# A change to a kernel

A Trainium2 kernel in Tile. Each change is traced through the code before it is run; then its result is given, and at the end why.

## The inputs

From the reference program:

~~~python
D_MODEL = 1024
BATCH = 1
SEQ = 256
DEPTH = 2
N_HEADS = 8
N_KV_HEADS = 2
HEAD_DIM = 64
ATTN_WIDTH = N_HEADS * HEAD_DIM
KV_WIDTH = N_KV_HEADS * HEAD_DIM
WINDOW = 128
ROT_DIM = HEAD_DIM // 4
ROPE_THETA = 500000.0
HGRN_HEADS = 4
HGRN_HEAD_DIM = 128
HGRN_WIDTH = HGRN_HEADS * HGRN_HEAD_DIM
CHUNK = 64
NORM_EPS = 1e-6
MASK_VALUE = -1e30
SPLITS = (ATTN_WIDTH, KV_WIDTH, KV_WIDTH, ATTN_WIDTH,
          HGRN_WIDTH, HGRN_WIDTH, HGRN_WIDTH, HGRN_WIDTH,
          D_MODEL, D_MODEL)
IN_WIDTH = 2 * ATTN_WIDTH + 2 * KV_WIDTH + 4 * HGRN_WIDTH + 2 * D_MODEL
N_MIXERS = 2
N_A = (DEPTH + 1) // 2
N_B = DEPTH // 2
A_HEADS = 16
A_QK_DIM = 64
A_V_DIM = 64
A_KV_RANK = 256
IDX_HEADS = 8
IDX_DIM = 64
TOPK_MAX = 256
A_SPLITS = [A_HEADS * A_QK_DIM,
            A_HEADS * A_QK_DIM + A_KV_RANK,
            A_HEADS * A_QK_DIM + A_KV_RANK + IDX_HEADS * IDX_DIM,
            A_HEADS * A_QK_DIM + A_KV_RANK + IDX_HEADS * IDX_DIM + IDX_DIM]
B_HEADS = 8
def setup_inputs(seed=0):
    out = dict(first_inputs(seed))
    for name, value in second_inputs(seed + 1).items():
        if name != "x":
            out[name + "_2"] = value
    return out
def setup_inputs(seed=0):
    import zlib
    import numpy as np
    out = dict(_drawn_inputs(seed))
    spreads = {}
    factors = {'norm_w': 3.656,
     'attn_sinks': 8.0,
     'hgrn_norm_w': 5.477,
     'lb_logits': 8.0,
     'ada_b_2': 3.616,
     'a_kv_norm_2': 8.0,
     'b_subln_2': 8.0}
    for name, (base, spread) in spreads.items():
        noise = np.random.default_rng([zlib.crc32(name.encode()), seed]).standard_normal(out[name].shape)
        drawn = base * np.exp(spread * noise) if base else spread * noise
        out[name] = __import__('jax').numpy.asarray(drawn.astype(out[name].dtype))
    for name, factor in factors.items():
        out[name] = (out[name] * factor).astype(out[name].dtype)
    return out
~~~

## The kernel

This version passes the check below. Parts that the changes do not touch are left out, as marked.

~~~python
import bisect
import math
from contextlib import ExitStack
import numpy as np
import concourse.bass as bass
import concourse.tile as tile
from concourse import mybir
from concourse._compat import with_exitstack
F32 = mybir.dt.float32
F32R = mybir.dt.float32r
I32 = mybir.dt.int32
AF = mybir.ActivationFunctionType
ALU = mybir.AluOpType
AX = mybir.AxisListType
P = 128
T = 256
D = 1024
KD = D // P
DEPTH = 2
NEG = -1e30
HOLD = 130.0
GAP = 10000.0
HOLDERS = ("V", "S")
LEAD = 300
CYCLIC = ("raw", "hi", "lo")
SLOTS = {"raw": 3, "hi": 5, "lo": 5, "s4": 20, "tmp": 4, "s2": 9, "s1": 5, "s16": 48, "bankA": 4, "bankB": 4}
TAKEN = -3e38
DN_ALPHA = (2 * DEPTH) ** 0.25
LAM_INIT = 0.8 - 0.6 * math.exp(-0.3 * 1)
LEVELS = (1, 2, 4, 8, 16, 32, 64)
C_ID = 0
C_WIN = C_ID + P
C_TRI = C_WIN + P
C_TREE = C_TRI + P
C_RST = C_TREE + 64 * len(LEVELS)
C_FREQ = C_RST + 64
C_HOT = C_FREQ + 8
C_ONE = C_HOT + 384
C_END = C_ONE + 1
# ... lines 40 to 48 left out
        lo = 2 * m * (r // m)
# ... lines 50 to 61 left out
class XT:
    def __init__(self, hi, lo):
        self.parts = hi, lo
    def at(self, part, k, s):
        t = self.parts[part]
        per = t[0].shape[1]
        return t[k // per][:, k % per, s]
    def blk(self, part, k0, n, s):
        t = self.parts[part]
        per = t[0].shape[1]
        return t[k0 // per][:, k0 % per:k0 % per + n, s]
class Logical:
    def __init__(self, plan, cls, shape, dtype, name):
        self.plan, self.cls, self.shape, self.dtype, self.name = plan, cls, tuple(shape), dtype, name
        self.seen = []
        self.users = []
        self.slot = None
        self.real = None
        self.whole = cls.startswith("bank")
        n = 1
        for s in self.shape[1:]:
            n *= s
        idx = np.arange(n).reshape(self.shape[1:])
        self.view = View(self, (0, self.shape[0]), idx, ())
class View:
    def __init__(self, root, parts, idx, steps):
        self.root, self.parts, self.idx, self.steps = root, parts, idx, steps
    @property
    def shape(self):
        return (self.parts[1] - self.parts[0],) + self.idx.shape
    def __getitem__(self, key):
        if not isinstance(key, tuple):
            key = (key,)
        p, rest = key[0], key[1:]
        a, b, _ = p.indices(self.parts[1] - self.parts[0])
        parts = (self.parts[0] + a, self.parts[0] + b)
        return View(self.root, parts, self.idx[rest] if rest else self.idx, self.steps + (("get", key),))
    def bitcast(self, dt):
        return View(self.root, self.parts, self.idx, self.steps + (("bitcast", dt),))
    def to_broadcast(self, shape):
        return View(self.root, self.parts, np.broadcast_to(self.idx, tuple(shape[1:])),
                    self.steps + (("to_broadcast", shape),))
    def rearrange(self, pattern, **sizes):
        left, right = (side.replace("(", " ( ").replace(")", " ) ").split()[1:] for side in pattern.split("->"))
        groups, cur, names = [], None, []
        for tok in left:
            if tok == "(":
                cur = []
            elif tok == ")":
                groups.append(cur)
                cur = None
            elif cur is not None:
                cur.append(tok)
            else:
                groups.append([tok])
        dims = []
        for g, size in zip(groups, self.idx.shape, strict=True):
            known = 1
            for n in g:
                known *= sizes.get(n, 1)
            for n in g:
                dims.append(sizes.get(n, size // known))
                names.append(n)
        out = self.idx.reshape(dims)
        order, merged, cur = [], [], None
        for tok in right:
            if tok == "(":
                cur = []
            elif tok == ")":
                merged.append(cur)
                cur = None
            else:
                order.append(names.index(tok))
                if cur is not None:
                    cur.append(tok)
                else:
                    merged.append([tok])
        out = out.transpose(order)
        size = dict(zip(names, dims))
        shape = []
        for g in merged:
            n = 1
            for t in g:
                n *= size[t]
            shape.append(n)
        return View(self.root, self.parts, out.reshape(shape), self.steps + (("rearrange", (pattern, sizes)),))
    def resolve(self):
        ap = self.root.real
        for kind, arg in self.steps:
            if kind == "get":
                ap = ap[arg]
            elif kind == "rearrange":
                ap = ap.rearrange(arg[0], **arg[1])
            elif kind == "raw":
                ap = arg(ap)
            else:
                ap = getattr(ap, kind)(arg)
        return ap
    def mask(self):
        flat = np.unique(self.idx)
        a, b = int(flat[0]), int(flat[-1]) + 1
        return (a, b, None if b - a == flat.size else flat)
def overlap(x, y):
    (p, m), (q, n) = x, y
    if p[0] >= q[1] or q[0] >= p[1] or m[0] >= n[1] or n[0] >= m[1]:
        return False
    if m[2] is None and n[2] is None:
        return True
    if m[2] is None:
        return bool(((n[2] >= m[0]) & (n[2] < m[1])).any())
    if n[2] is None:
        return bool(((m[2] >= n[0]) & (m[2] < n[1])).any())
    return bool(np.intersect1d(m[2], n[2], assume_unique=True).size)
def covers(x, y):
    (p, m), (q, n) = x, y
    if p[0] > q[0] or p[1] < q[1] or m[0] > n[0] or m[1] < n[1]:
        return False
    if m[2] is None:
        return True
    if n[2] is None:
        return False
    return m[2].size >= n[2].size and bool(np.isin(n[2], m[2], assume_unique=True).all())
# ... lines 184 to 186 left out
WAIT = {("S", "S"): 153.0, ("S", "V"): 142.0, ("S", "PE"): 271.0, ("S", "SP"): 80.0,
# ... lines 188 to 190 left out
class Plan:
    WINDOW, COLUMNS = 3413.333, 3060.0
    def __init__(self, slots):
        self.ops = []
        self.tiles = []
        self.slots = slots
        self.anchor = True
        self.names = {}
    def tile(self, cls, shape, dtype, name):
        n = self.names[name] = self.names.get(name, -1) + 1
        t = Logical(self, cls, shape, dtype, f"{name}_{n}")
        self.tiles.append(t)
        return t.view
# ... lines 204 to 233 left out
    def after(self, o, q):
        if q is not None and q is not o and q not in o.preds:
            o.preds.add(q)
            q.succs.append(o)
# ... lines 238 to 244 left out
        after = {}
# ... lines 246 to 259 left out
    def schedule(self, engines, table_cost=1283.0, hwdge=450.0, dma_first=1150.0):
        WINDOW, COLUMNS = self.WINDOW, self.COLUMNS
# ... lines 262 to 393 left out
    def emit(self, make):
        for o in self.order:
            for t in o.tiles:
                if t.real is None:
                    t.real = make(t)
            res = lambda v: v.resolve() if isinstance(v, View) else v
            o.call(*[res(v) for v in o.args], **{k: res(v) for k, v in o.kw.items()})
class Recorder:
    def __init__(self, plan, eng, real, cost):
        self._p, self._e, self._r, self._c = plan, eng, real, cost
# ... lines 404 to 418 left out
TABLES = {AF.Exp: "exp", AF.Sigmoid: "sigmoid", AF.Ln: "ln", AF.Sin: "sin"}
def free_size(v):
    n = 1
    for s in v.shape[1:]:
        n *= s
    return n
# ... lines 425 to 444 left out
def cost_scalar(name, args, kw):
    n = free_size(args[0])
    c = (51 if args[1].root.whole else 94) + n / 1.2
    c += 93 * ("accum_out" in kw) + 93 * sum(isinstance(kw.get(k), View) for k in ("scale", "bias"))
    return c, TABLES.get(args[2]), ""
def cost_tensor(name, args, kw):
    if name == "transpose":
        return 107.0, 256.0, "pe"
    n = free_size(args[2])
    share = args[1].shape[0] / 128.0
    if args[1].root.dtype == F32R:
        return 2 + max(n, 256) / 2.4, n * share, "pe"
    return 4 + max(4 * n, 512) / 2.4, 4 * n * share, "pe"
def cost_dma(name, args, kw):
    v = args[0] if isinstance(args[0], View) else args[1]
    run = min(x.shape[-1] for x in args if hasattr(x, "shape"))
    return free_size(v) * 4 * v.shape[0] / 360.0 * (2 if run < 128 else 1), None, "dma"
def raw_view(v, fn):
    return View(v.root, v.parts, v.idx, v.steps + (("raw", fn),))
def rows(ap, off, n, parts=P):
    return bass.AP(tensor=ap.tensor, offset=ap.offset + off, ap=[[0, parts], [1, n]])
def record(nc, plan, a, out, dbg):
    slots = plan.slots
    V = Recorder(plan, "V", nc.vector, cost_vector)
    S = Recorder(plan, "S", nc.scalar, cost_scalar)
    PE = Recorder(plan, "PE", nc.tensor, cost_tensor)
    SP = Recorder(plan, "SP", nc.sync, cost_dma)
    def fixed(shape, dt, name):
        cls = "fixed_" + name
        slots[cls] = 1
        return plan.tile(cls, shape, dt, name)
    def dram(shape, name):
        cls = "dram"
        slots[cls] = slots.get(cls, 0) + 1
        return plan.tile(cls, shape, F32, name)
    def big(name, dt=F32):
        return plan.tile("s4", [P, 1024], dt, name)
    def tmpE(name):
        return plan.tile("tmp", [P, 1024], F32, name)
    tmpW = tmpE
    def half(name, dt=F32):
        return plan.tile("s2", [P, 512], dt, name)
    def small(name, n=16, dt=F32):
        return plan.tile("s16" if n <= 16 else "s1", [P, n], dt, name)
    def bankA(name):
        return plan.tile("bankA", [P, 512], F32, name)
    def bankB(name):
        return plan.tile("bankB", [P, 512], F32, name)
    def tt(o, x, y, op):
        return V.tensor_tensor(o, x, y, op=op)
    def stt(o, x, s, y, op0, op1, **kw):
        return V.scalar_tensor_tensor(o, x, s, y, op0=op0, op1=op1, **kw)
    def ts(o, x, s1, s2_, op0, op1=None):
        if op1 is None:
            return V.tensor_scalar(o, x, s1, None, op0=op0)
        return V.tensor_scalar(o, x, s1, s2_, op0=op0, op1=op1)
    def act(o, x, f, **kw):
        return S.activation(o, x, f, **kw)
    def later_load(dst, src):
        q = plan.ops[max(0, len(plan.ops) - 1 - LEAD)]
        plan.after(SP.dma_start(dst, src), q)
    def mm(o, l, r, first, last=False):
        return PE.matmul(o, l, r, start=first, stop=last, skip_group_check=True)
    def dump(name, ap):
        if name in dbg:
            SP.dma_start(dbg[name], ap)
    MUL, ADD, SUB, MAX, MIN = ALU.mult, ALU.add, ALU.subtract, ALU.max, ALU.min
# ... lines 512 to 517 left out
    def wunit(src, k, n, name):
        raw = plan.tile("raw", [P, 2048], F32, "raw")
        rv = raw[:, :k * n].rearrange("p (k n) -> p k n", k=k)
        SP.dma_start(rv, src)
        return split(rv, k, n, name)
    def split(rv, k, n, name):
        per = 1024 // n
        outs = []
        for k0 in range(0, k, per):
            kk = min(per, k - k0)
            hi = plan.tile("hi", [P, 1024], F32R, "whi")
            lo = plan.tile("lo", [P, 1024], F32R, "wlo")
# ... lines 530 to 535 left out
    def wcols(w, nk, c0, n, name):
        wv = w.rearrange("(k p) n -> p k n", p=P)
        per = max(1, 2048 // n)
        res = []
        for k0 in range(0, nk, per):
            kk = min(per, nk - k0)
            res += wunit(wv[:, k0:k0 + kk, c0:c0 + n], kk, n, name)
            background(1)
        return res
    def mm3_tok(o, xT, k, tb, w, first, last):
        s = slice(tb * P, tb * P + P)
        mm(o, xT.at(0, k, s), w[0], first)
        mm(o, xT.at(0, k, s), w[1], False)
        mm(o, xT.at(1, k, s), w[0], False, last)
    def mm3_feat(o, wh, wl, xT, k, s, first, last):
        mm(o, wh, xT.at(0, k, s), first)
        mm(o, wh, xT.at(1, k, s), False)
        mm(o, wl, xT.at(0, k, s), False, last)
    def gemm_tok(xT, ws, n, evac):
        nk = len(ws)
        for tb in range(2):
            o = bankA("gt")
            for k in range(nk):
                mm3_tok(o[:, :n], xT, k, tb, ws[k], k == 0, k == nk - 1)
            evac(tb, o[:, :n])
    def gemm_feat(xT, ws, n, evac):
        nk = len(ws)
        for c in range(0, n // P, 2):
            o = bankA("gf").rearrange("p (c t) -> p c t", c=2)
            for cc in range(2):
                cs = slice((c + cc) * P, (c + cc + 1) * P)
                for k in range(nk):
                    mm3_feat(o[:, cc], ws[k][0][:, cs], ws[k][1][:, cs], xT, k, slice(0, T),
                             cc == 0 and k == 0, False)
            evac(c // 2, o)
    def gemm_out(w, xT, evac):
        acc = [[bankA("go") for _ in range(2)] for _ in range(2)]
        for kh in range(2):
            ws = [wunit(w.rearrange("(k p) n -> p k n", p=P)[:, 4 * kh:4 * kh + 4, 512 * ch:512 * ch + 512], 4, 512,
                        "wo") for ch in range(2)]
            background(2)
            for i in range(4):
                tb, ch = (i % 2, i // 2) if kh == 0 else (i // 2, i % 2)
                for k in range(4):
                    mm3_tok(acc[tb][ch], xT, 4 * kh + k, tb, ws[ch][k], kh == 0 and k == 0, kh == 1 and k == 3)
        for tb in range(2):
            evac(tb, acc[tb])
    def new_xT(name, nk=8):
        return XT(*([big(f"{name}{w}{i}", F32R).rearrange("p (k t) -> p k t", k=4) for i in range(nk // 4)]
                    for w in "hl"))
    def new_xT4(name):
        return new_xT(name, 4)
    def to_xT(src, xT, k0, tb, n=4, dst=None):
        o = bankB("tr").rearrange("p (k t) -> p k t", k=4)
        for j in range(n):
            PE.transpose(o[:, j], src[:, j * P:(j + 1) * P], ident)
        s = slice(tb * P, tb * P + P)
        put_xT(o[:, :n], xT, k0, n, s)
    def to_xT_affine(src, xT, k0, tb, A, B=None):
        o = bankB("tr").rearrange("p (k t) -> p k t", k=4)
        for j in range(4):
            PE.transpose(o[:, j], src[:, j * P:(j + 1) * P], ident)
        s = slice(tb * P, tb * P + P)
        hi, lo = (xT.blk(w, k0, 4, s) for w in (0, 1))
        if B is None:
            for j in range(4):
                act(hi[:, j], o[:, j], AF.Copy, scale=A[:, k0 + j:k0 + j + 1])
                stt(lo[:, j], o[:, j], A[:, k0 + j:k0 + j + 1], hi[:, j].bitcast(F32), MUL, SUB)
            return
        f = half("aff").rearrange("p (k t) -> p k t", k=4)
        for j in range(4):
            ts(f[:, j], o[:, j], A[:, k0 + j:k0 + j + 1], B[:, k0 + j:k0 + j + 1], MUL, ADD)
        act(hi, f, AF.Copy)
        tt(lo, f, hi.bitcast(F32), SUB)
    def put_xT(src, xT, k0, n, s):
        hi = xT.blk(0, k0, n, s)
        act(hi, src, AF.Copy)
        tt(xT.blk(1, k0, n, s), src, hi.bitcast(F32), SUB)
    def rsqrt(dst, ssq, n, scale, eps):
        v = small("rv", 8)[:, :n]
        y = small("ry", 8)[:, :n]
        t = small("rt", 8)[:, :n]
        b = small("rb", 8, I32)[:, :n]
        s26 = 2.0 ** 26
        ts(v, ssq, scale * s26, eps * s26, MUL, ADD)
        ts(b, v.bitcast(I32), 1, None, ALU.logical_shift_right)
        ts(y.bitcast(I32), b, -1.0, float(0xDF3759DF - 2 ** 32), MUL, ADD)
        for i, c in enumerate((3.0, 12.0, 768.0)):
            if n == 1:
                stt(t, y, v, y, MUL, MUL)
            else:
                tt(t, y, y, MUL)
                tt(t, t, v, MUL)
            stt(dst if i == 2 else y, t, c, y, SUB, MUL)
    pending = []
    def background(n):
        for _ in range(n):
            if pending:
                go = pending.pop(0)
                if go is not None:
                    go()
    def flush():
        while pending:
            background(1)
    xsrc = a["x"].rearrange("o (b p) d -> p (o b) d", p=P)
    SP.dma_start(x[:, 0], xsrc[:, 0])
    SP.dma_start(cst, a["consts"])
    SP.dma_start(x[:, 1], xsrc[:, 1])
    vec1, vec2 = half("vec1")[:, :P], half("vec2")[:, :P]
    VG, VB, VF, VC, VL, VN = 0, 32, 64, 72, 80, 88
    V.memset(vec1, 0.0)
    V.memset(vec2, 0.0)
    for r0, name, n in ((VG, "ln_g_2", 32), (VB, "ln_b_2", 32), (VF, "final_norm_w", 8), (VC, "c_2", 8),
                        (VL, "lb_logits", 8), (VN, "norm_w", 16)):
        s = a[name]
        SP.dma_start(vec1[r0:r0 + n], bass.AP(tensor=s.tensor, offset=s.offset, ap=[[P, n], [1, P]]))
    s = a["ada_b_2"]
    SP.dma_start(vec2[:96], bass.AP(tensor=s.tensor, offset=s.offset, ap=[[P, 96], [1, P]]))
    pos_i = fixed([P, 2], I32, "pos_i")
    SP.dma_start(pos_i, a["positions"].rearrange("o (b p) -> p (o b)", p=P))
    sinkr = fixed([P, 2, 8], F32, "sinkr")
    SP.dma_start(sinkr, rows(a["attn_sinks"], 0, 16).rearrange("p (l h) -> p l h", l=2))
# ... lines 658 to 682 left out
    CC = fixed([P, 2, 16], F32, "CC")
    SS = fixed([P, 2, 16], F32, "SS")
# ... lines 685 to 690 left out
    MAGIC = 1.5 * 2.0 ** 23
    for sh in (17, 6, 0):
# ... lines 693 to 703 left out
    act(hs, ang, AF.Sin, scale=0.5)
# ... lines 705 to 713 left out
    SH_T, SC_T, G_T, SH_C, SC_C, G_C = range(6)
    def ada_split(l, sp):
        accs = {}
        def unit(u):
            def go():
                raw = plan.tile("raw", [P, 2048], F32, "raw")
                rv = raw.rearrange("p (k n) -> p k n", k=2)
                wv = a["ada_w_2"][l].rearrange("(k p) n -> p k n", p=P)
                SP.dma_start(rv, wv[:, 2 * u:2 * u + 2, sp * D:(sp + 1) * D])
                if u == 0:
                    accs["a"] = big("acc")
                acc = accs["a"]
                for k in range(2):
                    kk = 2 * u + k
                    if kk == 0:
                        ts(acc, rv[:, k], sc_col[:, 0:1], None, MUL)
                    else:
                        stt(acc, rv[:, k], sc_col[:, kk:kk + 1], acc, MUL, ADD)
                if u == 3:
                    o = bankB("ad")
                    plan.anchor = False
                    for j in range(8):
                        PE.matmul(o[:, j:j + 1], acc[:, j * P:(j + 1) * P], one, start=j == 0, stop=True,
                                  skip_group_check=True)
                    plan.anchor = True
                    tt(modc[l][:, sp], o[:, :8], col2[:, l * 48 + sp * 8:l * 48 + sp * 8 + 8], ADD)
            return go
        return [unit(u) for u in range(4)]
    grow_d = [[dram([8, P], f"grow{l}{i}") for i in range(2)] for l in range(DEPTH)]
    affA = [fixed([P, 2, 8], F32, f"affA{l}") for l in range(DEPTH)]
    affB = [fixed([P, 2, 8], F32, f"affB{l}") for l in range(DEPTH)]
    def derive_aff(l, i):
        c = modc[l]
        sc, sh = (SC_T, SH_T) if i == 0 else (SC_C, SH_C)
        def go():
            if i == 0 and l == 0:
                stt(affA[l][:, i], c[:, sc], 1.0, col1[:, VF:VF + 8], ADD, MUL)
                V.tensor_copy(affB[l][:, i], c[:, sh])
                return
            n = 16 * l + 8 * i - 8 if i == 0 else 16 * l
            stt(affA[l][:, i], c[:, sc], 1.0, col1[:, VG + n:VG + n + 8], ADD, MUL)
            stt(affB[l][:, i], c[:, sc], 1.0, col1[:, VB + n:VB + n + 8], ADD, MUL)
            tt(affB[l][:, i], affB[l][:, i], c[:, sh], ADD)
        return go
    def derive_g(l, i):
        def go():
            d = small("gp1", 8)
            ts(d, modc[l][:, G_T if i == 0 else G_C], 1.0, None, ADD)
            o = bankB("dr")
            plan.anchor = False
            PE.transpose(o[:8, :P], d, ident)
            plan.anchor = True
            r = small("drow", P)
            V.tensor_copy(r[:8], o[:8, :P])
            SP.dma_start(grow_d[l][i], r[:8])
        return go
    def g_row(l, i):
        t = big("grow")
        later_load(t, raw_view(grow_d[l][i], lambda ap: bass.AP(tensor=ap.tensor, offset=ap.offset, ap=[[0, P], [1, D]])))
        return t
    def in_row(ap, off, name, n=D):
        t = big(name)
        later_load(t[:, :n], rows(ap, off, n))
        return t
    def ada(l, sps, then, spacing):
        us = [u for sp in sps for u in ada_split(l, sp)]
        for u in us:
            pending.extend([None] * spacing + [u])
        pending.extend(then)
    pending.extend([None] * 8)
    ada(0, (SC_T, SH_T), [derive_aff(0, 0)], 2)
    ada(0, (G_T,), [derive_g(0, 0)], 2)
    ada(0, (SC_C, SH_C), [derive_aff(0, 1)], 2)
    def softmax_group(banks, biases, nh, nk, den, nm, name, sink=None, pre=None):
        mx = small("mx")
        ps = []
        for j in range(2):
            s = half("sc" + name)
            sv = s[:, :nh * nk].rearrange("p (h k) -> p h k", h=nh)
            bv = banks[j][:, :nh * nk].rearrange("p (h k) -> p h k", h=nh)
            for i in range(nh):
                c = 2 * i + j
                V.tensor_tensor_reduce(sv[:, i], bv[:, i], biases(j, i), 1.0, -3.0e38, ADD, MAX, mx[:, c:c + 1])
            ps.append(sv)
        n = 2 * nh
        if sink is None:
            ts(nm[:, :n], mx[:, :n], -1.0, None, MUL)
        else:
            stt(nm[:, :n], mx[:, :n], -1.0, sink, MUL, MIN)
        for j in range(2):
            for i in range(nh):
                c = 2 * i + j
                act(ps[j][:, i], ps[j][:, i], AF.Exp, bias=nm[:, c:c + 1], accum_out=den[:, c:c + 1])
        return ps
# ... lines 808 to 823 left out
    def normed(tb):
        ssq = small("ssq", 8)
        h = tmpE("h")
        act(h, x[:, tb], AF.Square, accum_out=ssq[:, :1])
        rs = small("rs", 8)
        rsqrt(rs[:, :1], ssq[:, :1], 1, 1.0 / D, 1e-6)
        ts(h, x[:, tb], rs[:, :1], None, MUL)
        return h, rs
    def silu_tok(ws, xT, name):
        t = big(name)
        def evac(tb, o):
            d = t[:, tb * 512:(tb + 1) * 512]
            act(d, o, AF.Sigmoid)
            tt(d, d, o, MUL)
        gemm_tok(xT, ws, 512, evac)
        return t
    def first_layer(l):
# ... lines 841 to 843 left out
        xT = new_xT("hT")
        for tb in range(2):
            h, _ = normed(tb)
            for q in range(2):
                to_xT_affine(h[:, q * 512:(q + 1) * 512], xT, 4 * q, tb, col1[:, VN + 8 * l:VN + 8 * l + 8])
        vh = big("vh")
        def evac_v(tb, o):
            act(vh[:, tb * 512:(tb + 1) * 512], o, AF.Copy)
        gemm_tok(xT, wcols(w, KD, 2304, 512, "i"), 512, evac_v)
        kin, lf, qin = big("kin"), tmpW("lf"), big("qin")
        v4 = lambda t: t.rearrange("p (h t) -> p h t", h=4)
        def evac_f(c, o):
            d = slice(2 * c, 2 * c + 2)
            act(v4(lf)[:, d], o, AF.Sigmoid)
            act(v4(kin)[:, d], o, AF.Sigmoid, scale=-1.0)
            for h in range(2 * c, 2 * c + 2):
                ts(v4(lf)[:, h], v4(lf)[:, h], oml[:, l, h:h + 1], lb[:, l, h:h + 1], MUL, ADD)
                ts(v4(kin)[:, h], v4(kin)[:, h], oml[:, l, h:h + 1], None, MUL)
        gemm_feat(xT, wcols(w, KD, 1792, 512, "f"), 512, evac_f)
        def evac_q(c, o):
            d = slice(2 * c, 2 * c + 2)
            act(v4(qin)[:, d], o, AF.Sigmoid)
            tt(v4(qin)[:, d], v4(qin)[:, d], o, MUL)
        gemm_feat(xT, wcols(w, KD, 1280, 512, "q"), 512, evac_q)
        tiny = tmpE("tiny")
        BIG = 2.0 ** 80
# ... lines 870 to 881 left out
        AT = big("AT")
# ... lines 883 to 890 left out
        def pairs(t, m_):
            return t.rearrange("p (n two m) -> p n two m", two=2, m=m_)
        for li, m_ in enumerate(LEVELS):
            E = tmpE("E")
            W = tmpW("W")
# ... lines 896 to 917 left out
        E = tmpE("E")
        W = tmpW("W")
# ... lines 920 to 934 left out
        AX_ = half("AX")
# ... lines 936 to 941 left out
        for tb in range(2):
# ... lines 943 to 963 left out
        for tb in range(2):
            qkv.append(big("qkv"))
        wq = wcols(w, KD, 0, 512, "aq")
        def evac_aq(tb, o):
            act(qkv[tb][:, :512], o, AF.Copy, scale=0.125)
        gemm_tok(xT, wq, 512, evac_aq)
        def evac_kv(tb, o):
            act(qkv[tb][:, 512:768], o, AF.Copy)
# ... lines 972 to 975 left out
        for tb in range(2):
# ... lines 977 to 997 left out
        for tb in range(2):
# ... lines 999 to 1003 left out
            for p0, p1 in groups:
# ... lines 1005 to 1014 left out
                es = small("es", 8)
                tt(es[:, :2 * nh], nm[:, :2 * nh], nsink[:, hs_], SUB)
                act(es[:, :2 * nh], es[:, :2 * nh], AF.Exp)
                tt(es[:, :2 * nh], es[:, :2 * nh], den[:, :2 * nh], ADD)
                V.reciprocal(rden[:, hs_], es[:, :2 * nh])
                pT = transpose_probs(ps, nh, nk, "a")
                for c in range(2 * nh):
                    h = 2 * p0 + c
                    for kb in range(nk // P):
                        mm(o_ps[:, h * 64:(h + 1) * 64], pT[c, kb],
                           qkv[kb][:, 640 + 64 * (h // 4):704 + 64 * (h // 4)], firsto, kb == nk // P - 1)
                        firsto = False
            ao = half("ao")
            tt(ao.rearrange("p (h d) -> p h d", d=64), o_ps.rearrange("p (h d) -> p h d", d=64),
               rden[:, :, None].to_broadcast([P, 8, 64]), MUL)
            tt(ao, ao, zz[:, tb * 512:(tb + 1) * 512], MUL)
            dump(f"a{l}{tb}", ao)
            to_xT(ao, aT, 0, tb)
        mT = new_xT("mT")
        for ch in range(2):
            gates = []
            for gi, c0 in ((0, 3328), (1, 4352)):
                gt = big(f"gate{gi}").rearrange("p (c t) -> p c t", c=4)
                def evac_g(c, o):
                    act(gt[:, 2 * c:2 * c + 2], o, AF.Copy)
                gemm_feat(xT, wcols(w, KD, c0 + 512 * ch, 512, "gate"), 512, evac_g)
                act(gt, gt, AF.Sigmoid)
# ... lines 1042 to 1044 left out
            for c in range(2):
                banks = []
                for ws, xs in ((wa, aT), (wb, bT)):
                    o = bankA("up").rearrange("p (c t) -> p c t", c=2)
                    for cc in range(2):
                        cs = slice((2 * c + cc) * P, (2 * c + cc + 1) * P)
                        for k in range(4):
                            mm3_feat(o[:, cc], ws[k][0][:, cs], ws[k][1][:, cs], xs, k, slice(0, T),
# ... lines 1053 to 1060 left out
        def evac_o(tb, banks):
            for ch in range(2):
                xs = x[:, tb, 512 * ch:512 * ch + 512]
                tt(xs, xs, banks[ch], ADD)
        gemm_out(a["w_out"][l], mT, evac_o)
        dump(f"x{l}", x)
    def relative_bias():
        o = bankB("rb")
        q = plan.ops[-1]
        plan.after(PE.matmul(o[:16, :384], relx[:33], cst[:33, C_HOT:C_HOT + 384], start=True, stop=True), q)
        grow = half("grow")[:16, :384]
        V.tensor_copy(grow, o[:16, :384])
        skew = dram([16, P, 384], "skew")
        SP.dma_start(skew, grow[:, None, :].to_broadcast([16, P, 384]))
        return skew
    for l in range(DEPTH):
        first_layer(l)
        if l == 0:
            skew = relative_bias()
        if dbg.get("stop") == f"first{l}":
            return
    flush()
    tbias = [big(f"tbias{g}").rearrange("p (h k) -> p h k", h=4) for g in range(4)]
    for g in range(4):
        off = 4 * g * P * 384 + P - 1
        later_load(tbias[g], raw_view(skew, lambda ap, off=off: bass.AP(
            tensor=ap.tensor, offset=ap.offset + off, ap=[[383, P], [P * 384, 4], [1, 256]])))
    fw = in_row(a["final_norm_w"], 0, "fw")
    xT = new_xT("hT")
    for tb in range(2):
        h, rs = normed(tb)
        for q in range(2):
            to_xT_affine(h[:, q * 512:(q + 1) * 512], xT, 4 * q, tb, affA[0][:, 0], affB[0][:, 0])
        tt(x[:, tb], h, fw, MUL)
    dump("xf", x)
    def layer_norm(tb, banks, g1, gr, br, xT, A, B):
        t, h = tmpW("lnt"), tmpE("lnh")
        for q in range(2):
            s = slice(512 * q, 512 * q + 512)
            tt(t[:, s], banks[q], g1[:, s], MUL)
        sm = small("lsm", 8)
        stt(t, x[:, tb], DN_ALPHA, t, MUL, ADD, accum_out=sm[:, :1])
        ts(sm[:, 1:2], sm[:, :1], -1.0 / D, None, MUL)
        act(h, t, AF.Square, bias=sm[:, 1:2], accum_out=sm[:, 2:3])
        rs = small("rs", 8)
        rsqrt(rs[:, :1], sm[:, 2:3], 1, 1.0 / D, 1e-5)
        ts(t, t, sm[:, 1:2], rs[:, :1], ADD, MUL)
        if xT is not None:
            for q in range(2):
                to_xT_affine(t[:, q * 512:(q + 1) * 512], xT, 4 * q, tb, A, B)
        tt(t, t, gr, MUL)
        tt(x[:, tb], t, br, ADD)
    def out_proj(w, mT, l, xT):
        g1 = g_row(l, 0)
        gr, br = in_row(a["ln_g_2"], (2 * l) * D, "lng"), in_row(a["ln_b_2"], (2 * l) * D, "lnb")
        gemm_out(w, mT, lambda tb, banks: layer_norm(tb, banks, g1, gr, br, xT, affA[l][:, 1], affB[l][:, 1]))
    def mlp(l, xT, xT_next):
        last = l == DEPTH - 1
        acc = [[bankA("dn") for _ in range(2)] for _ in range(2)]
        w2v = a["mlp_w2_2"][l].rearrange("(k p) n -> p k n", p=P)
        for f in range(8):
            w1 = wcols(a["mlp_w1_2"][l], KD, 512 * f, 512, "w1")
            uT = new_xT4("uT")
            if f < 2:
                for tb in range(2):
                    o = bankB("uo")
                    for k in range(KD):
                        mm3_tok(o, xT, k, tb, w1[k], k == 0, k == KD - 1)
                    r = half("ur")
                    act(r, o, AF.Relu)
                    act(r, r, AF.Square)
                    to_xT(r, uT, 0, tb)
            else:
                for c in range(2):
                    o = bankB("uo").rearrange("p (c t) -> p c t", c=2)
                    for cc in range(2):
                        cs = slice((2 * c + cc) * P, (2 * c + cc + 1) * P)
                        for k in range(KD):
                            mm3_feat(o[:, cc], w1[k][0][:, cs], w1[k][1][:, cs], xT, k, slice(0, T),
                                     cc == 0 and k == 0, False)
                    r = half("ur").rearrange("p (c t) -> p c t", c=2)
                    act(r, o, AF.Relu)
                    act(r, r, AF.Square)
                    hi, lo = (uT.blk(w_, 2 * c, 2, slice(0, T)) for w_ in (0, 1))
                    V.tensor_copy(hi, r)
                    tt(lo, r, hi.bitcast(F32), SUB)
            w2 = []
            for k in range(0, 4, 2):
                w2 += wunit(w2v[:, 4 * f + k:4 * f + k + 2], 2, 1024, "w2")
                background(1)
            for tb in range(2):
                for ch in range(2):
                    for k in range(4):
                        cs = slice(512 * ch, 512 * ch + 512)
                        mm3_tok(acc[tb][ch], uT, k, tb, (w2[k][0][:, cs], w2[k][1][:, cs]),
                                f == 0 and k == 0, f == 7 and k == 3)
        g1 = g_row(l, 1)
        gr, br = in_row(a["ln_g_2"], (2 * l + 1) * D, "lng"), in_row(a["ln_b_2"], (2 * l + 1) * D, "lnb")
        A, B = (None, None) if last else (affA[l + 1][:, 0], affB[l + 1][:, 0])
        for tb in range(2):
            layer_norm(tb, acc[tb], g1, gr, br, xT_next, A, B)
    def dsa(xT, mT):
        w = a["a_w_in_2"][0]
        wv = w.rearrange("(k p) n -> p k n", p=P)
        kvn = in_row(a["a_kv_norm_2"], 0, "kvn", 256)
        cT = XT(*([half("cT" + w_, F32R).rearrange("p (k t) -> p k t", k=2)] for w_ in "hl"))
        ikT = half("ikT")[:, :T]
        iw = [small("iw", 8) for _ in range(2)]
        iscale = 8 ** -0.5 * 64 ** -0.5
        def evac_c(tb, o):
            ssq, rs = small("ssq", 8), small("rs", 8)
            ck = half("ck")
            ik = small("ik", P)
            act(ck[:, 256:], o[:, :256], AF.Square, accum_out=ssq[:, :1])
            act(ik.rearrange("p (e d) -> p e d", e=2), o[:, None, 256:320].to_broadcast([P, 2, 64]), AF.Copy)
            rsqrt(rs[:, :1], ssq[:, :1], 1, 1.0 / 256, 1e-5)
            stt(ck[:, :256], o[:, :256], rs[:, :1], kvn[:, :256], MUL, MUL)
            ts(iw[tb], o[:, 320:328], iscale, None, MUL)
            o2 = bankB("tc")
# ... lines 1180 to 1183 left out
        for k0 in (0, 4):
            raw = plan.tile("raw", [P, 2048], F32, "raw")
# ... lines 1186 to 1192 left out
        def evac_iq(tb, o):
            iq = half("iq")
            act(iq, o, AF.Copy)
            o2 = bankB("ti")
            for i in range(4):
                PE.transpose(o2[:, i * P:(i + 1) * P], iq[:, i * P:(i + 1) * P], ident)
            act(iqT[:, :, tb * P:(tb + 1) * P], o2.rearrange("p (i t) -> p i t", i=4), AF.Copy)
        gemm_tok(xT, wcols(w, KD, 1280, 512, "iq"), 512, evac_iq)
        selb = []
        for tb in range(2):
# ... lines 1203 to 1240 left out
        raw = plan.tile("raw", [P, 2048], F32, "raw")
        ukr = raw.rearrange("p (i r) -> p i r", i=8)
        SP.dma_start(ukr, uk)
        for q in range(2):
            wt = []
            for rc in range(2):
# ... lines 1247 to 1249 left out
                hi = plan.tile("hi", [P, 1024], F32R, "whi")[:, :512]
                lo = plan.tile("lo", [P, 1024], F32R, "wlo")[:, :512]
# ... lines 1252 to 1254 left out
            def evac_k(c, o):
                act(kT[q][:, 2 * c:2 * c + 2], o, AF.Copy)
# ... lines 1257 to 1259 left out
        raw = plan.tile("raw", [P, 2048], F32, "raw")
# ... lines 1261 to 1266 left out
            def evac_vv(tb, o):
                act(vt[tb][:, cs], o, AF.Copy)
# ... lines 1269 to 1271 left out
        for hg in range(2):
            def evac_q(c, o):
                act(qT[hg][:, 2 * c:2 * c + 2], o, AF.Copy, scale=0.125)
            gemm_feat(xT, wcols(w, KD, 512 * hg, 512, "dq"), 512, evac_q)
            for tb in range(2):
# ... lines 1277 to 1281 left out
                for p0 in range(0, 4, nh):
# ... lines 1283 to 1296 left out
                    den, nm = small("den"), small("nm")
                    ps = softmax_group(banks, lambda j, i: bs[j][:, i], nh, nk, den, nm, "d")
                    V.reciprocal(rden[:, 2 * p0:2 * p0 + 2 * nh], den[:, :2 * nh])
                    pT = transpose_probs(ps, nh, nk, "d")
                    for c in range(2 * nh):
                        h = 2 * p0 + c
                        hv = 8 * hg + h
                        for kb in range(nk // P):
                            mm(o_ps[:, h * 64:(h + 1) * 64], pT[c, kb], vt[kb][:, hv * 64:(hv + 1) * 64],
                               firsto, kb == nk // P - 1)
                            firsto = False
                ao = half("ao")
                tt(ao.rearrange("p (h d) -> p h d", d=64), o_ps.rearrange("p (h d) -> p h d", d=64),
                   rden[:, :, None].to_broadcast([P, 8, 64]), MUL)
                dump(f"dsa{tb}{hg}", ao)
                to_xT(ao, mT, 4 * hg, tb)
    def diff(xT, mT):
        w = a["b_w_in_2"][0]
        lr = small("lr", 256)
        later_load(lr, rows(a["b_lambda_2"], 0, 256))
        pr = small("lp", 256)
        l4 = lr.rearrange("p (m two d) -> p m two d", two=2, d=64)
        prv = pr[:, :P].rearrange("p (m d) -> p m d", d=64)
        tt(prv, l4[:, :, 0], l4[:, :, 1], MUL)
# ... lines 1321 to 1323 left out
        lam = small("lam", 8)
        tt(lam[:, :1], ls[:, 2:3], ls[:, 3:4], SUB)
        ts(lam[:, :1], lam[:, :1], LAM_INIT, None, ADD)
        sub = small("sub", P)
# ... lines 1328 to 1336 left out
            def evac_vv(tb, o):
                act(vt[tb][:, cs], o, AF.Copy)
            gemm_tok(xT, wcols(w, KD, 2048 + 512 * ch, 512, "bv"), 512, evac_vv)
        for hg in range(2):
            def evac_q(c, o):
                act(qT[hg][:, 2 * c:2 * c + 2], o, AF.Copy, scale=0.125)
            def evac_k(c, o):
                act(kT[hg][:, 2 * c:2 * c + 2], o, AF.Copy)
            gemm_feat(xT, wcols(w, KD, 512 * hg, 512, "bq"), 512, evac_q)
            gemm_feat(xT, wcols(w, KD, 1024 + 512 * hg, 512, "bk"), 512, evac_k)
            for tb in range(2):
# ... lines 1348 to 1351 left out
                for p0 in range(0, 4, nh):
# ... lines 1353 to 1372 left out
                    for n_, (i, kb) in enumerate(todo):
                        h = p0 + i
                        hv = 4 * hg + h
                        mm(o_ps[:, h * P:(h + 1) * P], pt[:, n_ * P:(n_ + 1) * P], vt[kb][:, hv * P:(hv + 1) * P],
                           firsto, kb == nk // P - 1)
                        firsto = False
                sq = half("sq")
                act(sq, o_ps, AF.Square)
                r4, rr = small("r4", 8), small("rr", 8)
                V.tensor_reduce(r4[:, :4], sq.rearrange("p (h d) -> p h d", h=4), AX.X, ADD)
                rsqrt(rr[:, :4], r4[:, :4], 4, 1.0 / P, 1e-5)
                ao = half("ao")
                av = ao.rearrange("p (h d) -> p h d", h=4)
                tt(av, o_ps.rearrange("p (h d) -> p h d", h=4), rr[:, :4, None].to_broadcast([P, 4, P]), MUL)
                tt(av, av, sub[:, None, :].to_broadcast([P, 4, P]), MUL)
                dump(f"diff{tb}{hg}", ao)
                to_xT(ao, mT, 4 * hg, tb)
    ada(0, (G_C,), [derive_g(0, 1)], 1)
    ada(1, (SC_T, SH_T), [derive_aff(1, 0)], 1)
    ada(1, (G_T,), [derive_g(1, 0)], 1)
    ada(1, (SC_C, SH_C), [derive_aff(1, 1)], 1)
    ada(1, (G_C,), [derive_g(1, 1)], 1)
    mT = new_xT("mT")
    dsa(xT, mT)
    if dbg.get("stop") == "dsa":
        return
    xT = new_xT("hT")
    out_proj(a["a_w_o_2"][0], mT, 0, xT)
# ... lines 1401 to 1404 left out
    mT = new_xT("hT")
    diff(xT2, mT)
    xT = new_xT("mT")
    out_proj(a["b_w_o_2"][0], mT, 1, xT)
    dump("xa1", x)
    mlp(1, xT, None)
    osrc = out.rearrange("o (b p) d -> p (o b) d", p=P)
    for tb in range(2):
        SP.dma_start(osrc[:, tb], x[:, tb])
@with_exitstack
def kernel_body(ctx: ExitStack, tc: tile.TileContext, a, out, dbg=None):
    nc = tc.nc
    plan = Plan(dict(SLOTS))
    record(nc, plan, a, out, dbg or {})
    plan.time = plan.schedule(("PE", "V", "S", "SP"))
    if dbg is not None:
        dbg["plan"] = plan
    sb = ctx.enter_context(tc.tile_pool(name="sb", bufs=1))
    ps = ctx.enter_context(tc.tile_pool(name="ps", bufs=1, space=bass.MemoryType.PSUM))
    dp = ctx.enter_context(tc.tile_pool(name="dp", bufs=1, space=bass.MemoryType.DRAM))
    ctx.enter_context(tc.manual_schedule())
    def make(t):
        pool = ps if t.whole else dp if t.cls == "dram" else sb
        tag = t.name if t.cls == "dram" else f"{t.cls}_{t.slot}"
        return pool.tile(list(t.shape), t.dtype, name=t.name, tag=tag, bufs=1)
    plan.emit(make)
_INS = ["x", "positions", "norm_w", "w_in", "attn_sinks", "hgrn_norm_w", "w_up_attn", "w_up_hgrn", "w_out",
# ... lines 1432 to 1434 left out
def kernel(**inputs):
# ... lines 1436 to 1442 left out
    for name in _INS + ["consts"]:
        arr = host_consts() if name == "consts" else _np.ascontiguousarray(inputs[name])
        arrays[f"in_{name}_dram"] = arr
        aps[name] = nc.dram_tensor(f"in_{name}_dram", arr.shape, _mybir.dt.from_np(arr.dtype),
                                   kind="ExternalInput").ap()
    out = nc.dram_tensor("out_0_dram", (1, T, D), _mybir.dt.float32, kind="ExternalOutput").ap()
# ... lines 1449 to 1453 left out
~~~

## The check

Each version is built for the chip and then run in the instruction-level simulator with its race detector on. The run must end, and the outputs must be finite and agree with the reference within bounds. A version can fail by a data race, a semaphore race, a deadlock, NaN or inf, wrong values, a read of memory that it has not written, or a refusal by the build. The simulator fills memory that was never written with NaN and refuses most reads of bytes that still belong to an earlier tile. Tile gives a tile its slot at its first write; tiles of one tag take their slots in the order in which the code first writes them, while other ready work may be reordered; a deadlock over slots is found when the kernel is built.

## Change 1, to the kernel above

~~~diff
--- before.py
+++ after.py
@@ -22,6 +22,8 @@
 GAP = 10000.0
 HOLDERS = ("V", "S")
 LEAD = 300
+ADA0, ADA1, ADA2 = 0, 1, (3, 3, 3, 3, 3)
+QUIET = (False, False, False, False)
 CYCLIC = ("raw", "hi", "lo")
 SLOTS = {"raw": 3, "hi": 5, "lo": 5, "s4": 20, "tmp": 4, "s2": 9, "s1": 5, "s16": 48, "bankA": 4, "bankB": 4}
 TAKEN = -3e38
@@ -628,13 +630,15 @@
                 tt(t, t, v, MUL)
             stt(dst if i == 2 else y, t, c, y, SUB, MUL)
     pending = []
+    quiet = [False]
     def background(n):
         for _ in range(n):
-            if pending:
+            if pending and not quiet[0]:
                 go = pending.pop(0)
                 if go is not None:
                     go()
     def flush():
+        quiet[0] = False
         while pending:
             background(1)
     xsrc = a["x"].rearrange("o (b p) d -> p (o b) d", p=P)
@@ -780,10 +784,10 @@
         for u in us:
             pending.extend([None] * spacing + [u])
         pending.extend(then)
-    pending.extend([None] * 8)
-    ada(0, (SC_T, SH_T), [derive_aff(0, 0)], 2)
-    ada(0, (G_T,), [derive_g(0, 0)], 2)
-    ada(0, (SC_C, SH_C), [derive_aff(0, 1)], 2)
+    pending.extend([None] * ADA0)
+    ada(0, (SC_T, SH_T), [derive_aff(0, 0)], ADA1)
+    ada(0, (G_T,), [derive_g(0, 0)], ADA1)
+    ada(0, (SC_C, SH_C), [derive_aff(0, 1)], ADA1)
     def softmax_group(banks, biases, nh, nk, den, nm, name, sink=None, pre=None):
         mx = small("mx")
         ps = []
@@ -850,6 +854,7 @@
         def evac_v(tb, o):
             act(vh[:, tb * 512:(tb + 1) * 512], o, AF.Copy)
         gemm_tok(xT, wcols(w, KD, 2304, 512, "i"), 512, evac_v)
+        quiet[0] = True
         kin, lf, qin = big("kin"), tmpW("lf"), big("qin")
         v4 = lambda t: t.rearrange("p (h t) -> p h t", h=4)
         def evac_f(c, o):
@@ -1030,6 +1035,7 @@
             tt(ao, ao, zz[:, tb * 512:(tb + 1) * 512], MUL)
             dump(f"a{l}{tb}", ao)
             to_xT(ao, aT, 0, tb)
+        quiet[0] = False
         mT = new_xT("mT")
         for ch in range(2):
             gates = []
@@ -1111,10 +1117,12 @@
         tt(t, t, gr, MUL)
         tt(x[:, tb], t, br, ADD)
     def out_proj(w, mT, l, xT):
+        quiet[0] = QUIET[1 + 2 * l]
         g1 = g_row(l, 0)
         gr, br = in_row(a["ln_g_2"], (2 * l) * D, "lng"), in_row(a["ln_b_2"], (2 * l) * D, "lnb")
         gemm_out(w, mT, lambda tb, banks: layer_norm(tb, banks, g1, gr, br, xT, affA[l][:, 1], affB[l][:, 1]))
     def mlp(l, xT, xT_next):
+        quiet[0] = False
         last = l == DEPTH - 1
         acc = [[bankA("dn") for _ in range(2)] for _ in range(2)]
         w2v = a["mlp_w2_2"][l].rearrange("(k p) n -> p k n", p=P)
@@ -1160,6 +1168,7 @@
         for tb in range(2):
             layer_norm(tb, acc[tb], g1, gr, br, xT_next, A, B)
     def dsa(xT, mT):
+        quiet[0] = QUIET[0]
         w = a["a_w_in_2"][0]
         wv = w.rearrange("(k p) n -> p k n", p=P)
         kvn = in_row(a["a_kv_norm_2"], 0, "kvn", 256)
@@ -1311,6 +1320,7 @@
                 dump(f"dsa{tb}{hg}", ao)
                 to_xT(ao, mT, 4 * hg, tb)
     def diff(xT, mT):
+        quiet[0] = QUIET[2]
         w = a["b_w_in_2"][0]
         lr = small("lr", 256)
         later_load(lr, rows(a["b_lambda_2"], 0, 256))
@@ -1387,11 +1397,10 @@
                 tt(av, av, sub[:, None, :].to_broadcast([P, 4, P]), MUL)
                 dump(f"diff{tb}{hg}", ao)
                 to_xT(ao, mT, 4 * hg, tb)
-    ada(0, (G_C,), [derive_g(0, 1)], 1)
-    ada(1, (SC_T, SH_T), [derive_aff(1, 0)], 1)
-    ada(1, (G_T,), [derive_g(1, 0)], 1)
-    ada(1, (SC_C, SH_C), [derive_aff(1, 1)], 1)
-    ada(1, (G_C,), [derive_g(1, 1)], 1)
+    for l, sps, then, spacing in ((0, (G_C,), derive_g(0, 1), ADA2[0]), (1, (SC_T, SH_T), derive_aff(1, 0), ADA2[1]),
+                                  (1, (G_T,), derive_g(1, 0), ADA2[2]), (1, (SC_C, SH_C), derive_aff(1, 1), ADA2[3]),
+                                  (1, (G_C,), derive_g(1, 1), ADA2[4])):
+        ada(l, sps, [then], spacing)
     mT = new_xT("mT")
     dsa(xT, mT)
     if dbg.get("stop") == "dsa":
~~~

### Trace

1. The diff, hunk by hunk.
 - Constants: `ADA0, ADA1, ADA2 = 0, 1, (3, 3, 3, 3, 3)` and `QUIET` with four False.
 - `background` gains a gate, `quiet[0]`; `flush` opens it.
 - First `ada` group: initial padding 8 becomes 0, spacing 2 becomes 1. Touches `modc[0]`, `affA[0]`, `affB[0]`, `grow_d[0][0]`, tags `raw`, `s4`, `bankB`.
 - `first_layer`: gate shut after the "i" GEMM, opened before `mT`.
 - `out_proj`, `dsa`, `diff`: gate set from `QUIET`; `mlp`: gate opened.
 - Second `ada` group: spacing 1 becomes 3. Touches `modc[0][:, G_C]`, `modc[1]`, `affA[1]`, `affB[1]`, `grow_d[0][1]`, `grow_d[1][0]`, `grow_d[1][1]`.
 No shape, dtype or `SLOTS` entry changes.

2. The gate. `quiet = [False]` is defined before `background` and mutated by item, so every closure sees the same list. `flush` sets it False before `while pending: background(1)`; otherwise that loop would never end. `QUIET[1 + 2 * l]` for l = 0, 1 gives indices 1 and 3; `QUIET[0]` and `QUIET[2]` serve `dsa` and `diff`. All are False, so the gate is shut only inside `first_layer`. It never holds back the second group.

3. First group. A unit costs spacing + 1 pops. Old length: 8 + (8·3 + 1) + (4·3 + 1) + (8·3 + 1) = 71. New length: (8·2 + 1) + (4·2 + 1) + (8·2 + 1) = 43.
 Question: can `affA[0]`, `affB[0]` or `grow_d[0][0]` be read before its writer is recorded? Their printed readers are the normalisation after both `first_layer` calls and `out_proj` for l = 0. Between them stands `flush()`, which empties the list whatever the gate did. Closed by `flush()`.

4. Does the earlier start of the first group read an input too early? The first unit reads `sc_col` and, at u == 3, `col2` and `one`. The setup that makes these comes before `first_layer` in the old version, though part of it is left out. `pending` runs only inside `background`, first called in a `wcols` or `gemm_out` of `first_layer`. Recorded order therefore still puts those writes first.

5. PSUM and accumulators in a unit. `accs["a"] = big("acc")` is made at u == 0 and used through u == 3. `bankB("ad")` is made and read back within one `go`. The matmuls start with `start=j == 0`, then write disjoint columns with the bits clear, so they overwrite. The Trainium skill's PSUM page states that rule: a matmul without `first_mm` overwrites where the bit is clear. Spacing does not alter it. A longer-lived `acc` holds one of 20 `s4` slots for longer, and slots are assigned by the partly omitted `schedule`.

6. Second group, lengths. In the list, each derive function comes after its own units.
 - G_C of layer 0: 4·(3+1) + 1 = 17, so `derive_g(0, 1)` is pop 17.
 - SC_T, SH_T of layer 1: 8·4 + 1 = 33, so `derive_aff(1, 0)` is pop 50.
 - G_T of layer 1: 17, so `derive_g(1, 0)` is pop 67.
 - SC_C, SH_C of layer 1: 33, so `derive_aff(1, 1)` is pop 100.
 - G_C of layer 1: 17, so `derive_g(1, 1)` is pop 117.
 With the old spacing 1 these were pops 9, 26, 35, 52 and 61.

7. Who pops? The printed calls are `background(1)` once per `wunit` in `wcols`, `background(2)` per `kh` in `gemm_out`, and `background(1)` per w2 unit in `mlp`. For nk = 8, n = 512, `per = max(1, 2048 // n)` = 4, so a `wcols` pops 2.
 - `dsa`: "iq" 2, "dq" 2·2 = 4; printed total 6.
 - `out_proj` l = 0: 2·2 = 4; running 10.
 - `mlp(0)`: each f has w1 2 and w2 2; f = 0 brings 14, f = 3 brings 26, f = 7 brings 42.
 - `diff`: "bv" for two values of `ch`, if that omitted loop has two, 4; "bq" and "bk" 2·(2 + 2) = 8; running 54.
 - `out_proj` l = 1: running 58.
 - `mlp(1)`: running 90.
 Parts of `dsa` and `diff` are left out, as are lines 1401 to 1404, where the `mlp(0)` call stands. Any pops or flush there are not visible.

8. Deadlines for the second group under the old spacing. `g_row(0, 1)` at the end of `mlp(0)` needs 9 of 42. `affA[1][:, 0]` in its `layer_norm` needs 26 of 42. `g_row(1, 0)` at the head of `out_proj` l = 1 needs 35 of 54. `affA[1][:, 1]` needs 52 of 58. `g_row(1, 1)` needs 61 of 90. Every one is met by printed calls alone, the fourth with 6 to spare.

9. The same deadlines with spacing 3.
 - `g_row(0, 1)`: 17 of 42, met.
 - `affA[1][:, 0]` and `affB[1][:, 0]` in `mlp(0)`: 50 of 42, short by 8.
 - `g_row(1, 0)`: 67 of 54, short by 13.
 - `affA[1][:, 1]`: 100 of 58, short by 42.
 - `g_row(1, 1)`: 117 of 90, short by 27.
 No printed `flush()` follows the one before `tbias`. After `mlp(1)` come only the output stores, so units still pending would never be recorded at all.

10. What an unmet deadline does. `layer_norm` calls `to_xT_affine(..., A, B)` with `A = affA[1][:, 0]`. It records `ts(f[:, j], o[:, j], A[:, k0 + j:...], B[:, ...], MUL, ADD)`. The only printed writer of `affA[1][:, 0]` is `derive_aff(1, 0)`, still in `pending`. Dependencies follow recorded order, so nothing places the later write before this read. The tile `fixed_affA1` would be read with no earlier write. For `grow_d[1][0]`, the `later_load` of a never-written DRAM tile has the same form.

11. Could hidden pops cover it? The omitted `dsa` lines include two raw loads for k0 in (0, 4), and the uv loads, each a natural place for a `background(1)`. That could shrink the shortage of 8. The 42 missing at `affA[1][:, 1]` would need many more calls, for instance inside the attention loops or `transpose_probs`, or a flush among lines 1401 to 1404. Those lines cannot be judged.

12. Forecast. The gate, the first group and the PSUM use close. The weak place is the tripled spacing: printed pops reach 42 where 50 are needed, then 58 where 100 are needed. On the printed lines, `mlp(0)`'s last `layer_norm` reads `affA[1][:, 0]` before any writer is recorded, which is met first and on every schedule. The expected failure is a read of never-written memory; omitted `background` calls are the only route to a pass.

Verdict before the run: it reads memory that it has not written, or goes out of bounds (chance of passing: 30 in 100).

### Result

The version read memory that it had not written, or went out of bounds.

~~~text
RuntimeError: Attempt to read data for sbuf tensor affA1_0_7576 (id: 1086) accessed memory that's uninitialized
~~~

## Trying a fix

Steps 9 and 10 found it: affA1_0 in the message is fixed tile `affA[1]`, read while `derive_aff` still waits in `pending`. Tensor suffix 7576 and id 1086 do not say which half. The third tuple in `ADA2` must fit every deadline, including both `grow_d[1]` rows.

~~~diff
--- before.py
+++ after.py
@@ -23,5 +23,5 @@
 HOLDERS = ("V", "S")
 LEAD = 300
-ADA0, ADA1, ADA2 = 0, 1, (3, 3, 3, 3, 3)
+ADA0, ADA1, ADA2 = 0, 1, (2, 1, 1, 1, 3)
 QUIET = (False, False, False, False)
 CYCLIC = ("raw", "hi", "lo")
~~~

The derive functions now fall at pops 13, 30, 39, 56 and 73, against printed limits of 42, 42, 54, 58 and 90, so each writer is recorded before its reader. The tightest margin is two pops and rests on the likely two-pass "bv" loop. The gate and the first group stay. Slot pressure in the partly omitted `schedule`, or a later fault hidden by this read, remains a smaller risk. Chance of passing: 87 in 100.

The patched version passed the check.

The pass bears out that recording the producers earlier removes the unwritten read; it was not run on a chip. The patch cures the order but takes back three of the five wider spacings wholly and one partly. "The third tuple in `ADA2`" is wrong: `ADA2` is itself one tuple, the third value assigned on its line. Nor "must" the spacing change: draining `pending` before those reads would do too. The two-pop margin rests on a guess about a left-out loop, and a True in `QUIET` could break it.

## Why change 1 failed

The rule comes from the code: `derive_aff(1, 0)`, the only printed writer of `affA[1][:, 0]`, is recorded only when `background` pops it from `pending`. In the passing kernel, spacing 1 put that writer at pop 26, which protected the same read.

A chip would be harmed too: the program itself reads the scale before writing it, so `layer_norm` would scale by leftover SBUF bytes (not run).

The trace in hindsight. Steps 6 to 10 decided it; their counts hold on a recount. A side remark in step 2 is wrong, and it decides nothing: without its reset the loop in `flush` would still end, since `first_layer` has reopened the gate by then.

The result settles step 11's doubt as far as needed: left-out pops did not save every reader of `affA[1]`. It does not show how many hidden pops exist. Step 10's dependence on recorded order rests partly on left-out recorder lines, and the message agrees with it.

The message reports neither of step 9's shortages at `g_row(1, 0)` and `g_row(1, 1)`; since it names no column, it does not tell the one at `affA[1][:, 1]` from the one at `affA[1][:, 0]`. The patched version has none of these shortages by step 7's count, since its queue is shorter before each of these readers.

To carry over. When a change alters the spacing, order or gating of a queue of deferred producers, count the pops up to each producer and the pops available before each consumer is recorded. Where the available pops fall short, the consumer is recorded before its producer unless something else forces the queue; with no earlier write to those bytes, it reads memory that was never written.
